# A change to a kernel

A Trainium2 kernel in raw Bass. Each change is traced through the code before it is run; then its result is given, and at the end why.

## The inputs

From the reference program:

~~~python
D_MODEL = 1024
BATCH = 1
SEQ = 1024
DEPTH = 2
GRID_W = 64
CTX_LEN = 256
HEAD_DIM = 64
N_FREQ = HEAD_DIM // 4
RET_HEADS = 4
SWA_Q_HEADS = 8
SWA_KV_HEADS = 2
GDN_HEADS = 4
RET_W = RET_HEADS * HEAD_DIM
SWA_W = SWA_Q_HEADS * HEAD_DIM
SWA_KV_W = SWA_KV_HEADS * HEAD_DIM
GDN_W = GDN_HEADS * HEAD_DIM
MIX_W = RET_W + SWA_W + GDN_W
IN_W = 4 * RET_W + SWA_W + 2 * SWA_KV_W + 4 * GDN_W + 4 * GDN_HEADS
WINDOW = 128
Q_BLOCK = 128
RET_CHUNK = 64
GDN_CHUNK = 64
CONV_W = 3
D_FF = ((8 * D_MODEL + 3 * 256 - 1) // (3 * 256)) * 256
ROPE_BASE = 10000.0
EPS = 1e-6
NEG_INF = -1e30
N_MOD = 6
kernel_name = 'hybrid_parallel_heads_dit_block'
_drawn_inputs = setup_inputs
def setup_inputs(seed: int = 0) -> dict:
    key = jax.random.key(seed)
    ks = jax.random.split(key, 20)
    def nrm(k, shape, scale):
        return jax.random.normal(k, shape, jnp.float32) * scale
    dt = jnp.exp(jax.random.uniform(ks[15], (DEPTH, 2, GDN_HEADS), jnp.float32,
                                    minval=np.log(1e-3), maxval=np.log(1e-1)))
    return {
        'x': nrm(ks[0], (BATCH, SEQ, D_MODEL), 1.0),
        'c': nrm(ks[1], (BATCH, D_MODEL), 1.0),
        'ctx': nrm(ks[2], (BATCH, CTX_LEN, D_MODEL), 1.0),
        'c_ctx': nrm(ks[3], (D_MODEL,), 1.0),
        'ada_w': nrm(ks[4], (DEPTH, D_MODEL, N_MOD * D_MODEL), 0.5 * D_MODEL ** -0.5),
        'ada_b': nrm(ks[5], (DEPTH, N_MOD * D_MODEL), 0.02),
        'norm_mix_w': 1.0 + nrm(ks[6], (DEPTH, D_MODEL), 0.02),
        'norm_ffn_w': 1.0 + nrm(ks[7], (DEPTH, D_MODEL), 0.02),
        'w_in': nrm(ks[8], (DEPTH, D_MODEL, IN_W), D_MODEL ** -0.5),
        'ret_rate': 5.0 + jnp.arange(RET_HEADS, dtype=jnp.float32) + nrm(ks[9], (DEPTH, 2, RET_HEADS), 0.1),
        'ret_norm_w': 1.0 + nrm(ks[10], (DEPTH, RET_W), 0.02),
        'swa_sinks': nrm(ks[11], (DEPTH, SWA_Q_HEADS), 1.0),
        'gdn_conv_w': nrm(ks[12], (DEPTH, CONV_W, 3 * GDN_W), CONV_W ** -0.5),
        'gdn_a_log': jnp.log(jax.random.uniform(ks[13], (DEPTH, 2, GDN_HEADS), jnp.float32,
                                                minval=1.0, maxval=16.0)),
        'gdn_dt_bias': dt + jnp.log(-jnp.expm1(-dt)),
        'gdn_norm_w': 1.0 + nrm(ks[14], (DEPTH, HEAD_DIM), 0.02),
        'w_out': nrm(ks[16], (DEPTH, MIX_W, D_MODEL), MIX_W ** -0.5),
        'w_ffn_in': nrm(ks[17], (DEPTH, D_MODEL, 2 * D_FF), D_MODEL ** -0.5),
        'w_ffn_out': nrm(ks[18], (DEPTH, D_FF, D_MODEL), D_FF ** -0.5),
        'final_norm_w': 1.0 + nrm(ks[19], (D_MODEL,), 0.02),
    }
def setup_inputs(seed=0):
    import zlib
    import numpy as np
    out = dict(_drawn_inputs(seed))
    spreads = {}
    factors = {'norm_mix_w': 7.427,
     'norm_ffn_w': 6.519,
     'ret_norm_w': 8.0,
     'swa_sinks': 8.0,
     'gdn_norm_w': 8.0,
     'final_norm_w': 2.833}
    for name, (base, spread) in spreads.items():
        noise = np.random.default_rng([zlib.crc32(name.encode()), seed]).standard_normal(out[name].shape)
        drawn = base * np.exp(spread * noise) if base else spread * noise
        out[name] = __import__('jax').numpy.asarray(drawn.astype(out[name].dtype))
    for name, factor in factors.items():
        out[name] = (out[name] * factor).astype(out[name].dtype)
    return out
~~~

## The kernel

This version passes the check below. Parts that the changes do not touch are left out, as marked.

~~~python
from contextlib import ExitStack
import numpy as np
import concourse.bass as bass
from concourse import mybir
ALU = mybir.AluOpType
ACT = mybir.ActivationFunctionType
AX = mybir.AxisListType
F32 = mybir.dt.float32
F32R = mybir.dt.float32r
P = 128
DM = 1024
KC = DM // P
CTX, LAT = 256, 1024
TOK = CTX + LAT
TILES = TOK // P
DEPTH = 2
HD = 64
RH, SH, GH = 4, 8, 4
IN_W = 2832
GROUPS, GW = 6, IN_W // 6
# ... lines 21 to 31 left out
ROWS = R0 + TOK + 3 + P
def row_of(t):
    return R0 + 1 + t * P + (t >= 2)
def token_slices(lo):
    full = [(0, 256), (256, 512), (768, 512)]
    return full if lo == 0 else full[1:]
class Stage:
    def __init__(self, nc, name):
        self.nc, self.name, self.sems = nc, name, []
# ... lines 41 to 43 left out
    def sb(self, name, shape, dt=F32):
        return self.mem.enter_context(self.nc.sbuf_tensor(f"{self.name}_{name}", shape, dt))
    def ps(self, name, shape, dt=F32):
        return self.mem.enter_context(self.nc.psum_tensor(f"{self.name}_{name}", shape, dt))
    def sem(self, name):
        s = self.mem.enter_context(self.nc.semaphore(f"{self.name}_{name}"))
        self.sems.append(s)
        return s
# ... lines 52 to 62 left out
        self.parts, self.cs, self.ada_w, self.ada_b, self.norms, self.ident, self.mods = parts, cs, ada_w, ada_b, norms, ident, mods
        self.turns = sum(n for layer, first, n in parts)
        self.halves = 2 * self.turns
# ... lines 66 to 70 left out
        self.bias, self.product = alloc("m_bias", [NM]), alloc("m_product", [NM, 2])
        self.scales = [(i, turn) for i, (layer, first, n) in enumerate(parts) for turn in (1, 4) if first <= turn < first + n]
        self.smalls = 16 * (1 + len(parts) + len(self.scales))
        self.nw = alloc("m_nw", [max(len(self.scales), 1), KC])
# ... lines 75 to 78 left out
        self.w_in = [st.sem(f"m_w_in{u}") for u in range(2)]
    def half_of(self, i):
        turn = i // 2
        for layer, first, n in self.parts:
# ... lines 83 to 87 left out
        at = 0
        for i, (layer, first, n) in enumerate(self.parts):
# ... lines 90 to 94 left out
        layer, col = self.half_of(i)
# ... lines 96 to 140 left out
        at = 0
        for i, (layer, first, n) in enumerate(self.parts):
# ... lines 143 to 186 left out
def normed(nc, st, x, scale, mod, shift0, lo, hi_t, lo_t, ones, eps, bufs=None, ms=None, x_landed=None):
    slices = token_slices(lo)
    if bufs is None:
        bufs = ([st.sb(f"sq{u}", [P, 512])[:] for u in range(2)], [st.sb(f"scaled{u}", [P, 512])[:] for u in range(2)],
                [st.sb(f"inv{s}", [P, n])[:] for s, (t0, n) in enumerate(slices)])
        ms = [st.ps(f"ms{s}", [P, 512]) for s in range(len(slices))]
    sq, scaled, inv = bufs
    squared, summed, rooted, inverted = st.sem("squared"), st.sem("summed"), st.sem("rooted"), st.sem("inverted")
    scaled_s, rounded, h_ready = st.sem("scaled"), st.sem("rounded"), st.sem("h_ready")
    def act_norm(act, between=None):
        def square(s, k):
            t0, n = slices[s]
            i = s * KC + k
            if x_landed is not None and k == 0:
                act.wait_ge(x_landed[s], 16)
            if i >= 2:
                act.wait_ge(summed, i - 1)
            act.activation(sq[i % 2][:, 0:n], x[:, k, t0:t0 + n], ACT.Square).then_inc(squared, 1)
# ... lines 205 to 225 left out
    def pe_sum(pe, s):
        t0, n = slices[s]
        for k in range(KC):
            pe.wait_ge(squared, s * KC + k + 1)
            pe.matmul(ms[s][:, 0:n], ones[:], sq[(s * KC + k) % 2][:, 0:n], start=(k == 0), stop=(k == KC - 1)).then_inc(summed, 1)
    def dve_norm(dve):
        def scale_one(i):
            s, k = i // KC, i % KC
            t0, n = slices[s]
            v = 1 if t0 < CTX else 0
            if k == 0:
                dve.wait_ge(rooted, s + 1)
                dve.reciprocal(inv[s], inv[s]).then_inc(inverted, 1)
                dve.wait_ge(inverted, s + 1)
            if i >= 2:
                dve.wait_ge(h_ready, i - 1)
            dve.scalar_tensor_tensor(scaled[i % 2][:, 0:n], x[:, k, t0:t0 + n], scale[:, k, v:v + 1], inv[s],
                                     ALU.mult, ALU.mult).then_inc(scaled_s, 1)
        def rest(i):
            s, k = i // KC, i % KC
            t0, n = slices[s]
            v = 1 if t0 < CTX else 0
            dve.wait_ge(rounded, i + 1)
            dve.scalar_tensor_tensor(lo_t[:, k, t0:t0 + n], scaled[i % 2][:, 0:n], mod[:, shift0 + k, v:v + 1],
                                     hi_t[:, k, t0:t0 + n].bitcast(F32), ALU.add, ALU.subtract).then_inc(h_ready, 1)
        parts = len(slices) * KC
        scale_one(0)
        for i in range(parts):
            if (i + 1) % KC == 0:
                rest(i)
                if i + 1 < parts:
                    scale_one(i + 1)
            else:
# ... lines 259 to 265 stand in the diff
        h_hi = st.sb("h_hi", [P, KC, TOK], F32R)
        h_lo = st.sb("h_lo", [P, KC, TOK], F32R)
        raw = st.sb("raw", [P, KC, GW])
        w_hi = st.sb("w_hi", [P, KC, GW], F32R)
        w_lo = st.sb("w_lo", [P, KC, GW], F32R)
# ... lines 271 to 302 stand in the diff
        ab = st.sb("ab", [P, TILES, 16])
        sm = st.sb("sm", [P, 3, 8])
        al, dtb = sm[:, 0, :], sm[:, 1, :]
# ... lines 306 to 310 left out
        w_landed = [st.sem(f"w_landed{k}") for k in range(KC)]
        w_rounded, w_split, w_used = st.sem("w_rounded"), st.sem("w_split"), st.sem("w_used")
        psum_done, copied_a, copied_d, stored = st.sem("psum_done"), st.sem("copied_a"), st.sem("copied_d"), [st.sem(f"stored{b}") for b in range(NO)]
# ... lines 314 to 340 left out
        NB = 2 * TILES * GH
# ... lines 342 to 344 left out
        prod = [xs(4), side[0:NB, 0:2048].rearrange("p (s c j) -> p s c j", s=2, c=32)]
# ... lines 346 to 361 left out
        with nc.Block() as block:
# ... lines 363 to 550 left out
                        pool.tensor_tensor(nk.rearrange("p (a h n) -> p a h n", a=2, h=4), over_dirs(kh), per_head(nt[:]), ALU.mult).then_inc(s["nk"], 1)
# ... lines 552 to 632 left out
                        dve.tensor_copy(gv, cv[:, 512:768]).then_inc(s["gv"], 1)
# ... lines 634 to 673 left out
                        split_lo(GROUPS - 1)
                    substitute(dve, 0, step)
            @block.tensor
            def _(pe):
# ... lines 678 to 690 stand in the diff
                            mm.then_inc(w_used, 1)
                    mm.then_inc(psum_done, 1)
                def part(phase, j):
                    def got(*names):
# ... lines 695 to 716 left out
                    if phase == 3:
# ... lines 718 to 722 left out
                        for odd, bank, name in ((0, b_h, "prod_e"), (1, b_k, "prod_o")):
                            for pair in range(2):
                                for c in range(2):
                                    d, i = slice(64 * odd, 64 * odd + 64), slice(64 * c, 64 * c + 64)
                                    for o, rhs in ((0, khT), (128, qhT)):
# ... lines 728 to 737 stand in the diff
                        part(phase, j)
class WeightUnits:
    def __init__(self, st, units):
        self.units = units
        self.raw = [st.sb(f"raw{u}", [P, DM]) for u in range(2)]
        self.hi = [st.sb(f"w_hi{u}", [P, DM], F32R) for u in range(2)]
        self.lo = [st.sb(f"w_lo{u}", [P, DM], F32R) for u in range(2)]
        self.landed = [st.sem(f"w_landed{u}") for u in range(2)]
        self.rounded = [st.sem(f"w_rounded{u}") for u in range(2)]
        self.ready = [st.sem(f"w_ready{u}") for u in range(2)]
        self.used = [st.sem(f"w_used{u}") for u in range(2)]
    def load_all(self, sp, turns):
        with sp.Fori(0, turns) as n:
            for u in range(2):
                sp.wait_ge(self.ready[u], n)
                sp.dma_start(self.raw[u][:], self.units[bass.ds(n * 2 + u, 1)].rearrange("a p n -> (a p) n")).then_inc(self.landed[u], 16)
    def round(self, act, u, n):
# ... lines 755 to 760 stand in the diff
def three_passes(pe, out, w_hi, w_lo, b_hi, b_lo, first, last, begun=None):
    mm = pe.matmul(out, w_hi, b_hi, start=first, stop=False)
    if begun is not None:
# ... lines 764 to 770 stand in the diff
    SETS = 8
    LAST, LSET = NFULL * TURNS, NFULL * SETS
    slices = token_slices(lo)
    with Stage(nc, f"ffn{layer}") as st:
        h_hi = st.sb("h_hi", [P, KC, TOK], F32R)
# ... lines 776 to 797 stand in the diff
                        mm = three_passes(pe, bank[u][s][:, 0:ln], w.hi[u][:, f], w.lo[u][:, f],
                                          h_hi[:, k, t0:t0 + ln], h_lo[:, k, t0:t0 + ln], k == 0, k == KC - 1,
                                          w.used[1 - u] if s == 0 and k == 0 else None)
                    mm.then_inc(full[u][s], 1)
        def act_up(act, j, c, n, b, before):
            for s, (t0, ln) in enumerate(slices):
                act.wait_ge(full[0][s], b + 1)
                act.wait_ge(free[1][s], b)
                act.activation(sil[:, t0:t0 + ln], bank[0][s][:, 0:ln], ACT.Silu).then_inc(free[0][s], 1)
            w.round(act, 0, n + 1)
            act.wait_ge(w.used[1], before + 1)
# ... lines 809 to 814 left out
            def rest(s):
                t0, ln = slices[s]
                dve.wait_ge(a_rounded, c * NS + s + 1)
                dve.tensor_tensor(a_lo[:, j, t0:t0 + ln], prod[:, t0:t0 + ln], a_hi[:, j, t0:t0 + ln].bitcast(F32),
                                  ALU.subtract).then_inc(a_ready, 1)
# ... lines 820 to 828 left out
        def pe_down(pe, n, b, js, each, c):
            pe.wait_ge(a_ready, (c - 1) * NS)
            for u in range(2):
                pe.wait_ge(w.ready[u], n + 1)
                wide = each * P
                for e in range(each):
                    i, use = e % 2, b + u * (each // 2) + e // 2
                    for s, (t0, ln) in enumerate(slices):
                        pe.wait_ge(free[i][s], use)
                        for j in range(js):
                            if j == js - 1:
                                pe.wait_ge(a_ready, (c - 1) * NS + s + 1)
                            f = slice(j * wide + e * P, j * wide + (e + 1) * P)
                            mm = three_passes(pe, bank[i][s][:, 0:ln], w.hi[u][:, f], w.lo[u][:, f],
# ... lines 843 to 849 stand in the diff
                    m = m0 + (u * each + e)
                    for s, (t0, ln) in enumerate(slices):
                        v = 1 if t0 < CTX else 0
                        dve.wait_ge(full[i][s], use + 1)
# ... lines 854 to 898 stand in the diff
                        pe_down(pe, g * TURNS + J + q, g * SETS + J + q * 2, J, 2, g * J + J)
                for j in range(REST):
                    pe_up(pe, LAST + j, LSET + j)
# ... lines 902 to 904 left out
T_W = 3072
F_RQ, F_RK = 0, 2
F_D, F_DN, F_RQD, F_GQD, F_GW = 4, 6, 0, 2, 4
F_N = F_D + 2 * F_DN
C_ID, C_LE, C_GE, C_GT, C_LT, C_C0, C_C1, C_DIST = range(8)
# ... lines 910 to 912 left out
    mats = [l == i, same & (l <= i), same & (l >= i), same & (l > i), same & (l < i),
            (l < 64) & (i >= 0), (l >= 64) & (i >= 0)]
    mats = [m.astype(np.float32) for m in mats] + [(i - l).astype(np.float32)]
    mats = np.stack(mats, 1)
    lc, ic = (np.arange(P) % 64)[:, None], np.arange(64)[None, :]
    tri = np.stack([lc <= ic, lc >= ic], 1).astype(np.float32)
# ... lines 919 to 924 left out
    for axis, at in enumerate((pos // 64, pos % 64)):
# ... lines 926 to 930 left out
def signals(st, names):
    return {n: st.sem(n) for n in names.split()}
# ... lines 933 to 947 left out
        b_y, b_g, b_u = [st.ps(f"b_{n}", [P, 512]) for n in "ygu"]
# ... lines 949 to 955 left out
        landed = [st.sem(f"landed{u}") for u in range(2)]
        zeroed = st.sem("zeroed")
        t_done, y_sum, y_out, g_sum, x_done = [st.sem(n) for n in ("t_done", "y_sum", "y_out", "g_sum", "x_done")]
        w_sum, u_sum, w_out, u_out, stored = [st.sem(n) for n in ("w_sum", "u_sum", "w_out", "u_out", "stored")]
# ... lines 960 to 965 left out
        ident = mats[:, C_ID, :]
# ... lines 967 to 1102 left out
                def first(t):
                    u = t % 2
                    act.wait_ge(s["turned_r"], t + 1)
                    if t >= 2:
                        act.wait_ge(o_feat[u], (t // 2) * 32)
                    act.activation(ft[u][:, 0:4, :].rearrange("p a n -> p (a n)"), b_r[:], ACT.Copy).then_inc(s["ftr"], 1)
                def second(t):
                    act.wait_ge(s["turned_q"], t + 1)
                    act.activation(swq[:, t].rearrange("p a n -> p (a n)"), b_q[:], ACT.Copy, scale=0.125).then_inc(s["sqT"], 1)
                    act.wait_ge(s["turned_k"], t + 1)
                    act.activation(swk[:, t * P:(t + 1) * P], b_k[:, 0:P], ACT.Copy).then_inc(s["skT"], 1)
# ... lines 1114 to 1227 left out
    def __init__(self, room, pack, feat, us):
        at = room.shape[1] - 3584
        cut = lambda lo, n: room[:, at + lo:at + lo + n]
        self.fd = cut(0, 1536).rearrange("p (d f n) -> p d f n", d=2, f=F_DN)
        self.kaz = [cut(1536 + 1024 * c, 1024).rearrange("p (d n) -> p d n", d=2) for c in range(2)]
        self.spare = [cut(lo, 512).rearrange("p (h n) -> p h n", h=4) for lo in (-1024, -512)]
        self.pack, self.feat = pack, feat
        self.loads = 16 * 6
# ... lines 1236 to 1253 left out
        S, Sg = st.sb("S", [P, 2, 2, P]), st.sb("Sg", [P, 2, 2, P])
# ... lines 1255 to 1258 left out
        far, keep, eg, kept = (st.sb(n, [P, 2, P]) for n in ("far", "keep", "eg", "kept"))
# ... lines 1260 to 1271 left out
        def tiles(eng, body):
            for t in range(TILES):
                body(t // 2, t % 2, t, 1 - t if t < 2 else TILES + 1 - t)
# ... lines 1275 to 1507 left out
        ident, edge = st.sb("ident", [P, P], F32R), st.sb("edge", [P, 2, P], F32R)
# ... lines 1509 to 1514 left out
        scale = st.sb("scale", [P, 4 * P])
        yf = [st.sb(f"yf{i}", [P, 4 * P]) for i in range(2)]
        b_s = [st.ps(f"b_s{i}", [P, 1024]) for i in range(2)]
        b_t0, b_t1, b_y, b_r = [st.ps(f"b_{n}", [P, 512]) for n in ("t0", "t1", "y", "r")]
# ... lines 1519 to 1654 left out
                dve.tensor_scalar(edge[:, 0, :], mats[:, C_DIST, :], 0.0, NEG, ALU.is_lt, ALU.mult).then_inc(s["ready"], 1)
                dve.tensor_scalar(edge[:, 1, :], mats[:, C_DIST, :], 0.0, NEG, ALU.is_gt, ALU.mult).then_inc(s["ready"], 1)
# ... lines 1657 to 1768 left out
def gated(nc, layer, t0, proj, norm_w, mats, o_ret, o_gdn, yr_hi, yr_lo, eps, beside):
    NG = (TILES - t0) // 2
    W = 2 * P
# ... lines 1772 to 1774 left out
    with Stage(nc, f"gate{layer}") as st:
        gin = yr_lo[:].bitcast(F32).rearrange("p a n -> p (a n)").rearrange("p (k b n) -> p k b n", k=10, b=2)
        nw = st.sb("nw", [P, 4])
        pick = st.sb("pick", [P, 2])
        sg = st.sb("sg", [P, 4, TOK])
        sq, yf = [[st.sb(f"{n}{u}", [P, 2, W]) for u in range(2)] for n in ("sq", "yf")]
        root, rstd = [[st.sb(f"{n}{u}", [P, 2, 2, 2]) for u in range(2)] for n in ("root", "rstd")]
        b_g, b_m, b_r = [[st.ps(f"b_{n}{i}", [P, 512]) for i in range(2)] for n in "gmr"]
# ... lines 1783 to 1789 left out
        with nc.Block() as block:
# ... lines 1791 to 1857 left out
                def square(k):
                    g, i = UNITS[k]
                    act.wait_ge(s["added"], k + 1)
                    if k >= 2:
                        act.wait_ge(s["summed"], k - 1)
                    act.activation(sq[k % 2][:], (o_ret, o_gdn)[i][:, 0, :, tokens(g)], ACT.Square).then_inc(s["squared"], 1)
# ... lines 1864 to 1885 left out
            def _(dve):
# ... lines 1887 to 1910 left out
                def rest(k):
                    g, i = UNITS[k]
                    dve.wait_ge(s["rounded"], k + 1)
                    dve.tensor_tensor(yr_lo[:, chunk[i]:chunk[i] + 2, tokens(g)], yf[k % 2][:], yr_hi[:, chunk[i]:chunk[i] + 2, tokens(g)].bitcast(F32),
                                      ALU.subtract).then_inc(s["split"], 1)
                invert(0)
                for k in range(NU):
                    if k + 1 < NU:
                        invert(k + 1)
                    norm(k)
                    gate(k)
# ... lines 1922 to 1928 stand in the diff
    with Stage(nc, f"mix{layer}") as st:
        w = WeightUnits(st, units)
        bank = [[st.ps(f"bank{u}{s}", [P, 512]) for s in range(NS)] for u in range(2)]
        full = [[st.sem(f"full{u}{s}") for s in range(NS)] for u in range(2)]
# ... lines 1933 to 1938 stand in the diff
                w.load_all(sp, TURNS)
            @block.gpsimd
            def _(pool):
                for u in range(2):
                    pool.wait_ge(w.landed[u], 16)
                    pool.sem_inc(weights_first, 1)
                for m in range(KC):
# ... lines 1946 to 1954 stand in the diff
                    for u in range(2):
                        pe.wait_ge(w.ready[u], n + 1)
                        for s, (t0, ln) in enumerate(slices):
                            pe.wait_ge(free[u][s], n)
# ... lines 1959 to 1963 left out
                            mm.then_inc(full[u][s], 1)
            @block.vector
            def _(dve):
                def add(m):
                    n, u = divmod(m, 2)
                    dve.wait_ge(x_in[m], 16)
                    for s, (t0, ln) in enumerate(slices):
                        v = 1 if t0 < CTX else 0
# ... lines 1972 to 1991 stand in the diff
                sp.dma_start(nw[:], norm_w).then_inc(s["set_in"], 16)
                for i in range(2 * KC):
                    sp.wait_ge(s["done"], i + 1)
                    at = slice((i // KC) * 512, (i // KC) * 512 + 512)
                    sp.dma_start(out[:, i % KC, at], y[:, i % KC, at]).then_inc(s["stored"], 16)
# ... lines 1997 to 2028 stand in the diff
        zero = st.sb("zero", [P, 768])
        loaded, zeroed, filled, stored = (st.sem(n) for n in ("loaded", "zeroed", "filled", "stored"))
        with nc.Block() as block:
            @block.sync
            def _(sp):
# ... lines 2034 to 2036 left out
                for dst in zeros:
                    sp.dma_start(dst, zero[0:dst.shape[0], 0:dst.shape[1]]).then_inc(stored, 16)
                sp.wait_ge(stored, 16 * len(zeros))
# ... lines 2040 to 2046 left out
def program(nc, x_in, cs, ada_w, ada_b, norm_mix, norm_ffn, w_in, small, sinks, conv_w, mix_norm, w_out, w_ffn,
            final_norm, mats_in, tri_in, ksteps_in, qsteps_in, rope, out):
    scratch = lambda name, shape: nc.dram_tensor(name, shape, F32, kind="Internal").ap()
    proj = scratch("proj", (ROWS, IN_W))
    pack = scratch("pack", (TILES, P, T_W))
    feat = scratch("feat", (TILES, P, F_N, P))
    diag = scratch("diag", (2, 4 * TILES, GH, 32, 32))
    inv = scratch("inv", (4 * TILES, GH, 2, 32, 32))
    tot = scratch("tot", (TILES, P, 16))
    x_mid = scratch("x_mid", (P, KC, TOK))
    us = scratch("us", (TILES, P, 512))
    with ExitStack() as mem:
        def sb(name, shape):
            return mem.enter_context(nc.sbuf_tensor(name, shape, F32))
        x = sb("x", [P, KC, TOK])
        mats, tri, ksteps, qsteps = sb("mats", [P, 8, P]), sb("tri", [P, 2, HD]), sb("ksteps", [P, 2]), sb("qsteps", [P, 2, P])
        ones, eps = sb("ones", [P, P]), sb("eps", [P, 1])
        mods = [(sb(f"mod{l}", [P, NMOD * KC, 2]), sb(f"amix{l}", [P, KC, 2]), sb(f"affn{l}", [P, KC, 2])) for l in range(DEPTH)]
        pads = [(P, P + 1), (R0 + 1 + CTX, R0 + 2 + CTX), (ROWS - P - 1, ROWS - P)]
        room = x[:].rearrange("p k n -> p (k n)")
        swq = room[:, 0:4 * TOK].rearrange("p (t c n) -> p t c n", t=TILES, c=4)
        swk = room[:, 4 * TOK:5 * TOK]
        x_landed = [mem.enter_context(nc.semaphore(f"x_landed{i}")) for i in range(len(token_slices(0)))]
# ... lines 2070 to 2082 stand in the diff
                    if name in apart:
                        return st.sb(name, [P] + shape)[:]
                    at = taken[0]
                    taken[0] = at + int(np.prod(shape))
                    flat = room[:, at:taken[0]]
# ... lines 2088 to 2092 left out
            with Stage(nc, f"o{layer}") as so:
                ys = [so.sb(f"ys_{n}", [P, 4, TOK], F32R) for n in ("hi", "lo")]
                with ExitStack() as first:
                    k_raw, q_first = [[first.enter_context(nc.sbuf_tensor(f"{n}{layer}{u}", [P, size], F32)) for u in range(2)] for n, size in (("k_raw", TOK), ("q_first", 4 * P))]
                    q_first = [q[:].rearrange("p (c n) -> p c n", c=4) for q in q_first]
                    meet(nc, layer, proj, rope, small, mats, ksteps, qsteps, pack, inv, feat, us, swq, swk, t0, k_raw, q_first)
                    window(nc, layer, t0, proj, swq, sinks, mats, *ys, k_raw, q_first, early)
                o_ret, o_gdn = so.sb("o_ret", [P, 2, 2, TOK]), so.sb("o_gdn", [P, 2, 2, TOK])
# ... lines 2101 to 2109 stand in the diff
        js = min(4, FC - j0)
        for j in range(j0, j0 + js):
            for half in range(2):
                c = w1[:, half * DFF + j * P:half * DFF + (j + 1) * P]
# ... lines 2114 to 2129 left out
    spread = lambda v: np.broadcast_to(v.reshape(1, -1), (P, v.size))
    mats, tri, ksteps, qsteps, rope = constants()
# ... lines 2132 to 2157 left out
~~~

## The check

Each version is built for the chip and then run in the instruction-level simulator with its race detector on. The run must end, and the outputs must be finite and agree with the reference within bounds. A version can fail by a data race, a semaphore race, a deadlock, NaN or inf, wrong values, a read of memory that it has not written, or a refusal by the build. The simulator fills memory that was never written with NaN and refuses most reads of bytes that still belong to an earlier tile. The race detector takes semaphore waits and drains, with what follows from them, as order. Queue order serves between TensorE's matmuls and transposes, except in the row-tile case below; on another engine it does not order a compute instruction's write after an earlier compute instruction's read, whatever the distance. It also counts as data races, when nothing orders them, two engines on one PSUM bank and 32-partition quadrant, reads included; two matmuls from different row tiles of one tiling mode into one bank and quadrant; and two Pool instructions in which different Q7 cores both read or both write the same 16 partitions, the cores being counted from each operand's start partition. A wait on an engine's compute instruction covers its earlier compute instructions. Most reads of SBUF or PSUM bytes last written under another tensor's name are refused, padding included.

## Change 1, to the kernel above

~~~diff
--- before.py
+++ after.py
@@ -259,7 +259,97 @@
                 scale_one(i + 1)
                 rest(i)
     return act_norm, pe_sum, dve_norm, h_ready
-def front(nc, layer, x, x_landed, x_copy, w_in, proj, mod, amix, ones, eps, conv_w, small, mats, tri, pack, feat, diag, inv, tot):
+def normed_from(nc, st, x, total, scale, mod, shift0, lo, hi_t, lo_t, ones, eps, ident, scaled, spread, sums):
+    slices = token_slices(lo)
+    root = st.sb("root", [P, TILES, 2])
+    summed, rooted, inverted, laid = st.sem("summed"), st.sem("rooted"), st.sem("inverted"), st.sem("laid")
+    scaled_s, rounded, h_ready, spread_s = st.sem("scaled"), st.sem("rounded"), st.sem("h_ready"), st.sem("spread")
+    warm = st.sb("warm", [P, 1])
+    tiles = lambda s: slice(slices[s][0] // P, (slices[s][0] + slices[s][1]) // P)
+    def pe_norm(pe):
+        def add_up(s):
+            for g in range(tiles(s).start, tiles(s).stop):
+                mm = pe.matmul(sums[:, 2 * g:2 * g + 2], total[:, g * P:(g + 1) * P], ones[:, 0:2], start=True, stop=True)
+            mm.then_inc(summed, 1)
+        def spread_out(s):
+            t0, n = slices[s]
+            pe.wait_ge(laid, s + 1)
+            pe.matmul(spread[s][:, 0:n], ones[:], total[:, t0:t0 + n], start=True, stop=True).then_inc(spread_s, 1)
+        add_up(0)
+        for s in range(1, len(slices)):
+            add_up(s)
+            spread_out(s - 1)
+        spread_out(len(slices) - 1)
+    def act_norm(act, first=None, second=None):
+        act.activation(warm[:], eps[:], ACT.Sqrt)
+        for s in range(len(slices)):
+            g = tiles(s)
+            act.wait_ge(summed, s + 1)
+            act.activation(root[:, g, :], sums[:, 2 * g.start:2 * g.stop].rearrange("p (g a) -> p g a", a=2), ACT.Sqrt, bias=eps[:]).then_inc(rooted, 1)
+        if first:
+            first(act)
+        for s, (t0, n) in enumerate(slices):
+            v = 1 if t0 < CTX else 0
+            for k in range(KC):
+                i = s * KC + k
+                act.wait_ge(scaled_s, i + 1)
+                act.activation(hi_t[:, k, t0:t0 + n], scaled[i % 2][:, 0:n], ACT.Identity, bias=mod[:, shift0 + k, v:v + 1]).then_inc(rounded, 1)
+            if s == 0 and second:
+                second(act)
+    def dve_norm(dve, first=None, second=None):
+        for s, (t0, n) in enumerate(slices):
+            g, each = tiles(s), [P, n // P, P]
+            dve.wait_ge(rooted, s + 1)
+            dve.reciprocal(root[:, g, :], root[:, g, :]).then_inc(inverted, 1)
+            dve.wait_ge(inverted, s + 1)
+            dve.scalar_tensor_tensor(total[:, t0:t0 + n].rearrange("p (g n) -> p g n", n=P), ident.unsqueeze(1).broadcast_to(each), float(DM),
+                                     root[:, g, 0:1].broadcast_to(each), ALU.mult, ALU.mult).then_inc(laid, 1)
+        if first:
+            first(dve)
+        def scale_one(i):
+            s, k = i // KC, i % KC
+            t0, n = slices[s]
+            v = 1 if t0 < CTX else 0
+            if k == 0:
+                dve.wait_ge(spread_s, s + 1)
+            if i >= 2:
+                dve.wait_ge(h_ready, i - 1)
+            dve.scalar_tensor_tensor(scaled[i % 2][:, 0:n], x[:, k, t0:t0 + n], scale[:, k, v:v + 1], spread[s][:, 0:n],
+                                     ALU.mult, ALU.mult).then_inc(scaled_s, 1)
+        parts = len(slices) * KC
+        scale_one(0)
+        for i in range(parts):
+            s, k = i // KC, i % KC
+            t0, n = slices[s]
+            v = 1 if t0 < CTX else 0
+            if i + 1 < parts:
+                scale_one(i + 1)
+            dve.wait_ge(rounded, i + 1)
+            dve.scalar_tensor_tensor(lo_t[:, k, t0:t0 + n], scaled[i % 2][:, 0:n], mod[:, shift0 + k, v:v + 1],
+                                     hi_t[:, k, t0:t0 + n].bitcast(F32), ALU.add, ALU.subtract).then_inc(h_ready, 1)
+            if i == KC - 1 and second:
+                second(dve)
+    return act_norm, pe_norm, dve_norm, h_ready
+class Squares:
+    def __init__(self, st, x, total, scratch, slices):
+        self.x, self.total, self.scratch, self.slices = x, total, scratch, slices
+        self.squared, self.gathered = st.sem("squared"), st.sem("gathered")
+    def square(self, act, m, s):
+        t0, n = self.slices[s]
+        i = m * len(self.slices) + s
+        j = i - len(self.slices)
+        if j >= 2:
+            act.wait_ge(self.gathered, j - 1)
+        to = self.total[:, t0:t0 + n] if m == 0 else self.scratch[j % 2][:, 0:n]
+        act.activation(to, self.x[:, m, t0:t0 + n], ACT.Square).then_inc(self.squared, 1)
+    def gather(self, dve, m, s):
+        t0, n = self.slices[s]
+        i = m * len(self.slices) + s
+        j = i - len(self.slices)
+        if m:
+            dve.wait_ge(self.squared, i + 1)
+            dve.tensor_tensor(self.total[:, t0:t0 + n], self.total[:, t0:t0 + n], self.scratch[j % 2][:, 0:n], ALU.add).then_inc(self.gathered, 1)
+def front(nc, layer, x, x_landed, x_copy, w_in, proj, mod, amix, ones, eps, conv_w, small, mats, tri, pack, feat, diag, inv, tot, total):
     with Stage(nc, f"frt{layer}") as st:
         SLOTS = GROUPS * TILES
         NA, NO = 3, 5
@@ -271,32 +361,36 @@
         out = st.sb("out", [P, NO, GW])
         acc = [st.ps(f"acc{b}", [P, 512]) for b in range(NA)]
         b_s, b_D, b_g, b_h, b_k = [st.ps(f"b_{n}", [P, 512]) for n in "sDghk"]
-        side = st.sb("side", [P, 3840])
+        side = st.sb("side", [P, 3840 - TOK])
+        kept = st.sb("kept", [P, TOK]) if total is None else total
         room = x[:].rearrange("p k n -> p (k n)")
-        taken = {"x": 0, "side": 0}
+        taken = {"x": 0, "side": 0, "kept": 0}
         def carve(where, shape):
             n = int(np.prod(shape))
             at = taken[where]
             taken[where] = at + n
-            flat = (room if where == "x" else side[:])[:, at:at + n]
+            flat = {"x": room, "side": side[:], "kept": kept[:]}[where][:, at:at + n]
             if len(shape) == 1:
                 return flat
             names = "abc"[:len(shape)]
             return flat.rearrange(f"p ({' '.join(names)}) -> p {' '.join(names)}", **dict(zip(names[:-1], shape[:-1])))
         slices = token_slices(0)
-        sq_n = [carve("side", [512]) for _ in range(2)]
         scaled_n = [carve("side", [512]) for _ in range(2)]
-        inv_n = [carve("side", [n]) for t0, n in slices]
-        taken["side"] = 0
-        act_norm, pe_sum, dve_norm, h_ready = normed(nc, st, x, amix, mod, 0, 0, h_hi, h_lo, ones, eps, (sq_n, scaled_n, inv_n), [b_s, b_D, b_g], x_landed)
+        if total is None:
+            sq_n = [carve("side", [512]) for _ in range(2)]
+            inv_n = [carve("kept", [n]) for t0, n in slices]
+            act_norm, pe_sum, dve_norm, h_ready = normed(nc, st, x, amix, mod, 0, 0, h_hi, h_lo, ones, eps, (sq_n, scaled_n, inv_n), [b_s, b_D, b_g], x_landed)
+        else:
+            act_norm, pe_norm, dve_norm, h_ready = normed_from(nc, st, x, kept, amix, mod, 0, 0, h_hi, h_lo, ones, eps, mats[:, C_ID, :], scaled_n, [b_s, b_D, b_g], b_h)
+        taken["side"] = taken["kept"] = 0
         pr, before, after = [[carve("x", [768]) for _ in range(2)] for _ in range(3)]
         cv, cw, sq = carve("x", [768]), carve("x", [3, 768]), carve("x", [512])
         gu, mb, e1 = (carve("x", [2, 4, 64]) for _ in range(3))
         kh, qh = carve("x", [256]), carve("x", [256])
         qg = carve("side", [2, 4, 64])
         khT, qhT = carve("side", [2, P]), carve("side", [2, P])
-        nk, lt = carve("side", [512]), carve("side", [8, 64])
-        gv = carve("side", [256])
+        nk, lt = carve("kept", [512]), carve("kept", [8, 64])
+        gv = carve("kept", [256])
         kt2, at2 = carve("side", [2, 256]), carve("side", [2, 256])
         gqd = carve("side", [2, 2, P])
         de = st.sb("de", [P, 2, 4, 64])
@@ -678,13 +772,14 @@
                 def project(q):
                     g, t = divmod(q, TILES)
                     tok = slice(t * P, (t + 1) * P)
-                    if g == 0:
-                        pe.wait_ge(h_ready, (1 + sum(t * P >= t0 + n for t0, n in slices)) * KC)
+                    at = sum(t * P >= t0 + n for t0, n in slices)
                     if q >= NA:
                         wait_copied(pe, q - NA)
                     for k in range(KC):
                         if t == 0:
                             pe.wait_ge(w_split, g * KC + k + 1)
+                        if g == 0:
+                            pe.wait_ge(h_ready, at * KC + k + 1)
                         for a, b, i in ((h_hi, w_hi, 0), (h_lo, w_hi, 1), (h_hi, w_lo, 2)):
                             mm = pe.matmul(acc[q % NA][:, 0:GW], a[:, k, tok], b[:, k, :], start=(k == 0 and i == 0), stop=(k == KC - 1 and i == 2))
                         if t == TILES - 1 and k < KC - 1:
@@ -728,10 +823,13 @@
                                         at = 256 * odd + o + 64 * pair
                                         mm = pe.matmul(bank[i, at:at + 64], khT[d, pair, i], rhs[d, pair, i], start=True, stop=True)
                             mm.then_inc(s[name], 1)
-                pe_sum(pe, 0)
-                pe_sum(pe, 1)
+                if total is None:
+                    pe_sum(pe, 0)
+                    pe_sum(pe, 1)
+                else:
+                    pe_norm(pe)
                 for q in range(SLOTS):
-                    if q == 2:
+                    if q == 2 and total is None:
                         pe_sum(pe, 2)
                     project(q)
                     for phase, j in phases(q):
@@ -755,6 +853,9 @@
         act.wait_ge(self.landed[u], n * 16 + 16)
         act.wait_ge(self.used[u], n + u)
         act.activation(self.hi[u][:], self.raw[u][:], ACT.Copy).then_inc(self.rounded[u], 1)
+    def round_first(self, act, u):
+        act.wait_ge(self.landed[u], 16)
+        act.activation(self.hi[u][:], self.raw[u][:], ACT.Copy).then_inc(self.rounded[u], 1)
     def rest(self, dve, u, n):
         dve.wait_ge(self.rounded[u], n + 1)
         dve.tensor_tensor(self.lo[u][:], self.raw[u][:], self.hi[u][:].bitcast(F32), ALU.subtract).then_inc(self.ready[u], 1)
@@ -764,7 +865,7 @@
         mm.then_inc(begun, 1)
     pe.matmul(out, w_hi, b_lo, start=False, stop=False)
     return pe.matmul(out, w_lo, b_hi, start=False, stop=last)
-def ffn(nc, layer, x, lo, units, mod, affn, ones, eps):
+def ffn(nc, layer, x, lo, units, mod, affn, ones, eps, ident, total):
     J = 4
     NFULL, REST = FC // J, FC % J
     TURNS = 6
@@ -776,22 +877,35 @@
         h_lo = st.sb("h_lo", [P, KC, TOK], F32R)
         a_hi = st.sb("a_hi", [P, J, TOK], F32R)
         a_lo = st.sb("a_lo", [P, J, TOK], F32R)
-        sil = st.sb("sil", [P, TOK])
+        sil = total
         prod = st.sb("prod", [P, TOK])
         bank = [[st.ps(f"bank{i}{s}", [P, 512]) for s in range(len(slices))] for i in range(2)]
-        bufs = ([st.sb(f"sq{u}", [P, 512])[:] for u in range(2)], [prod[:, 0:512], prod[:, 512:1024]],
-                [sil[:, t0:t0 + ln] for t0, ln in slices])
-        act_norm, pe_sum, dve_norm, h_ready = normed(nc, st, x, affn, mod, 3 * KC, lo, h_hi, h_lo, ones, eps, bufs, bank[1])
+        halves = [prod[:, 0:512], prod[:, 512:1024]]
+        act_norm, pe_norm, dve_norm, h_ready = normed_from(nc, st, x, total, affn, mod, 3 * KC, lo, h_hi, h_lo, ones, eps, ident, halves,
+                                                           bank[1], st.ps("sums", [P, 2 * TILES]))
+        squares = Squares(st, x, total, halves, slices)
         w = WeightUnits(st, units)
         full = [[st.sem(f"full{i}{s}") for s in range(len(slices))] for i in range(2)]
         free = [[st.sem(f"free{i}{s}") for s in range(len(slices))] for i in range(2)]
         a_rounded, a_ready = st.sem("a_rounded"), st.sem("a_ready")
         NS = len(slices)
+        def pe_first(pe):
+            for s, (t0, ln) in enumerate(slices):
+                for u in range(2):
+                    if s == 0:
+                        pe.wait_ge(w.ready[u], 1)
+                    for k in range(KC):
+                        if u == 0:
+                            pe.wait_ge(h_ready, s * KC + k + 1)
+                        f = slice(k * P, (k + 1) * P)
+                        begun = w.used[1] if u == 0 and s == 0 and k == 0 else w.used[0] if u == 1 and s == NS - 1 and k == 0 else None
+                        mm = three_passes(pe, bank[u][s][:, 0:ln], w.hi[u][:, f], w.lo[u][:, f],
+                                          h_hi[:, k, t0:t0 + ln], h_lo[:, k, t0:t0 + ln], k == 0, k == KC - 1, begun)
+                    mm.then_inc(full[u][s], 1)
         def pe_up(pe, n, b):
             for u in range(2):
                 pe.wait_ge(w.ready[u], n + 1)
                 for s, (t0, ln) in enumerate(slices):
-                    pe.wait_ge(h_ready, (s + 1) * KC)
                     pe.wait_ge(free[u][s], b)
                     for k in range(KC):
                         f = slice(k * P, (k + 1) * P)
@@ -843,7 +957,8 @@
                                               a_hi[:, j, t0:t0 + ln], a_lo[:, j, t0:t0 + ln], j == 0, j == js - 1,
                                               w.used[1 - u] if e == 0 and s == 0 and j == 0 else None)
                         mm.then_inc(full[i][s], 1)
-        def dve_down(dve, n, b, m0, each, more):
+        def dve_down(dve, n, b, m0, each, last):
+            behind = None
             for u in range(2):
                 for e in range(each):
                     i, use = e % 2, b + u * (each // 2) + e // 2
@@ -854,45 +969,59 @@
                         xs = x[:, bass.ds(m, 1), t0:t0 + ln].rearrange("p a n -> p (a n)")
                         dve.scalar_tensor_tensor(xs, bank[i][s][:, 0:ln], mod[:, bass.ds(m + 5 * KC, 1), v], xs,
                                                  ALU.mult, ALU.add).then_inc(free[i][s], 1)
-                if more:
+                        if last:
+                            if behind:
+                                squares.gather(dve, *behind)
+                            behind = (m, s)
+                if not last:
                     w.rest(dve, u, n + 1)
-        def act_down(act, n, more):
-            if more:
-                for u in range(2):
-                    w.round(act, u, n + 1)
+            if last:
+                squares.gather(dve, *behind)
+        def act_last(act, b, each):
+            for u in range(2):
+                for e in range(each):
+                    i, use = e % 2, b + u * (each // 2) + e // 2
+                    for s in range(NS):
+                        act.wait_ge(free[i][s], use + 1)
+                        squares.square(act, u * each + e, s)
+        def act_down(act, n):
+            for u in range(2):
+                w.round(act, u, n + 1)
         with nc.Block() as block:
             @block.sync
             def _(sp):
                 w.load_all(sp, LAST + REST + 1)
             @block.scalar
             def _(act):
-                act_norm(act, between=lambda act: w.round(act, 0, 0))
-                w.round(act, 1, 0)
+                act_norm(act, first=lambda act: w.round_first(act, 0), second=lambda act: w.round_first(act, 1))
                 with act.Fori(0, NFULL) as g:
                     with act.Fori(0, J) as j:
                         act_up(act, bass.ds(j, 1), g * J + j, g * TURNS + j, g * SETS + j, g * TURNS)
                     with act.Fori(0, 2) as q:
-                        act_down(act, g * TURNS + J + q, True)
+                        act_down(act, g * TURNS + J + q)
                 for j in range(REST):
                     act_up(act, bass.ds(j, 1), NFULL * J + j, LAST + j, LSET + j, LAST)
+                act_last(act, LSET + REST, 4)
             @block.vector
             def _(dve):
-                w.rest(dve, 0, 0)
-                dve_norm(dve)
-                w.rest(dve, 1, 0)
+                dve_norm(dve, first=lambda dve: w.rest(dve, 0, 0), second=lambda dve: w.rest(dve, 1, 0))
                 with dve.Fori(0, NFULL) as g:
                     with dve.Fori(0, J) as j:
                         dve_up(dve, bass.ds(j, 1), g * J + j, g * TURNS + j, g * SETS + j)
                     with dve.Fori(0, 2) as q:
-                        dve_down(dve, g * TURNS + J + q, g * SETS + J + q * 2, q * 4, 2, True)
+                        dve_down(dve, g * TURNS + J + q, g * SETS + J + q * 2, q * 4, 2, False)
                 for j in range(REST):
                     dve_up(dve, bass.ds(j, 1), NFULL * J + j, LAST + j, LSET + j)
-                dve_down(dve, LAST + REST, LSET + REST, 0, 4, False)
+                dve_down(dve, LAST + REST, LSET + REST, 0, 4, True)
             @block.tensor
             def _(pe):
-                for i in range(NS):
-                    pe_sum(pe, i)
-                with pe.Fori(0, NFULL) as g:
+                pe_norm(pe)
+                pe_first(pe)
+                with pe.Fori(1, J) as j:
+                    pe_up(pe, j, j)
+                with pe.Fori(0, 2) as q:
+                    pe_down(pe, J + q, J + q * 2, J, 2, J)
+                with pe.Fori(1, NFULL) as g:
                     with pe.Fori(0, J) as j:
                         pe_up(pe, g * TURNS + j, g * SETS + j)
                     with pe.Fori(0, 2) as q:
@@ -1922,7 +2051,7 @@
                     if k:
                         rest(k - 1)
                 rest(NU - 1)
-def mixed(nc, layer, lo, x, x_copy, units, mod, ys, yr):
+def mixed(nc, layer, lo, x, x_copy, units, mod, ys, yr, total):
     chunk = lambda half, k: ys[half][:, k - 2] if 2 <= k < 6 else yr[half][:, k % 6 + (2 if k >= 6 else 0)]
     slices = token_slices(lo)
     NS, TURNS = len(slices), KC // 2
@@ -1933,6 +2062,7 @@
         free = [[st.sem(f"free{u}{s}") for s in range(NS)] for u in range(2)]
         x_in = [st.sem(f"x_in{m}") for m in range(KC)]
         weights_first = st.sem("weights_first")
+        squares = Squares(st, x, total, [st.sb(f"sq{i}", [P, 512])[:] for i in range(2)], slices)
         with nc.Block() as block:
             @block.sync
             def _(sp):
@@ -1946,9 +2076,14 @@
                     pool.dma_start(x[:, m, lo:TOK], x_copy[:, m, lo:TOK]).then_inc(x_in[m], 16)
             @block.scalar
             def _(act):
-                with act.Fori(0, TURNS) as n:
-                    for u in range(2):
-                        w.round(act, u, n)
+                for u in range(2):
+                    w.round(act, u, 0)
+                for m in range(KC):
+                    for s in range(NS):
+                        act.wait_ge(free[m % 2][s], m // 2 + 1)
+                        squares.square(act, m, s)
+                    if m + 2 < KC:
+                        w.round(act, m % 2, m // 2 + 1)
             @block.tensor
             def _(pe):
                 with pe.Fori(0, TURNS) as n:
@@ -1972,20 +2107,23 @@
                         dve.wait_ge(full[u][s], n + 1)
                         dve.scalar_tensor_tensor(x[:, m, t0:t0 + ln], bank[u][s][:, 0:ln], mod[:, 2 * KC + m, v:v + 1], x[:, m, t0:t0 + ln],
                                                  ALU.mult, ALU.add).then_inc(free[u][s], 1)
+                        squares.gather(dve, m, s)
                 for u in range(2):
                     w.rest(dve, u, 0)
                 for m in range(KC):
                     add(m)
                     if m + 2 < KC:
                         w.rest(dve, m % 2, m // 2 + 1)
-def final(nc, x, norm_w, out, ones, eps):
+def final(nc, x, norm_w, out, ones, eps, ident, total):
+    slices = token_slices(CTX)
     with Stage(nc, "fin") as st:
         nw = st.sb("nw", [P, KC])
-        sq = [st.sb(f"sq{i}", [P, 512]) for i in range(2)]
-        root, inv = st.sb("root", [P, 512]), [st.sb(f"inv{i}", [P, 512]) for i in range(2)]
         y = st.sb("y", [P, KC, LAT])
-        ms = [st.ps(f"ms{s}", [P, 512]) for s in range(2)]
-        s = signals(st, "set_in squared summed rooted inverted done stored")
+        root, warm = st.sb("root", [P, TILES, 2]), st.sb("warm", [P, 1])
+        sums = st.ps("sums", [P, 2 * TILES])
+        spread = [st.ps(f"spread{s}", [P, 512]) for s in range(2)]
+        s = signals(st, "set_in summed rooted inverted laid spread done stored")
+        tiles = lambda i: slice(slices[i][0] // P, (slices[i][0] + slices[i][1]) // P)
         with nc.Block() as block:
             @block.sync
             def _(sp):
@@ -1997,32 +2135,35 @@
                 sp.wait_ge(s["stored"], 2 * KC * 16)
             @block.scalar
             def _(act):
-                for sl in range(2):
-                    t = CTX + 512 * sl
-                    for k in range(KC):
-                        i = sl * KC + k
-                        if i >= 2:
-                            act.wait_ge(s["summed"], i - 1)
-                        act.activation(sq[i % 2][:], x[:, k, t:t + 512], ACT.Square).then_inc(s["squared"], 1)
-                    act.wait_ge(s["summed"], (sl + 1) * KC)
-                    if sl:
-                        act.wait_ge(s["inverted"], 1)
-                    act.activation(root[:], ms[sl][:], ACT.Sqrt, bias=eps[:]).then_inc(s["rooted"], 1)
+                act.activation(warm[:], eps[:], ACT.Sqrt)
+                for i in range(2):
+                    g = tiles(i)
+                    act.wait_ge(s["summed"], i + 1)
+                    act.activation(root[:, g, :], sums[:, 2 * g.start:2 * g.stop].rearrange("p (g a) -> p g a", a=2), ACT.Sqrt,
+                                   bias=eps[:]).then_inc(s["rooted"], 1)
             @block.tensor
             def _(pe):
-                for i in range(2 * KC):
-                    pe.wait_ge(s["squared"], i + 1)
-                    pe.matmul(ms[i // KC][:], ones[:], sq[i % 2][:], start=(i % KC == 0), stop=(i % KC == KC - 1)).then_inc(s["summed"], 1)
+                for i in range(2):
+                    for g in range(tiles(i).start, tiles(i).stop):
+                        mm = pe.matmul(sums[:, 2 * g:2 * g + 2], total[:, g * P:(g + 1) * P], ones[:, 0:2], start=True, stop=True)
+                    mm.then_inc(s["summed"], 1)
+                for i, (t0, n) in enumerate(slices):
+                    pe.wait_ge(s["laid"], i + 1)
+                    pe.matmul(spread[i][:], ones[:], total[:, t0:t0 + n], start=True, stop=True).then_inc(s["spread"], 1)
             @block.vector
             def _(dve):
+                for i, (t0, n) in enumerate(slices):
+                    g, each = tiles(i), [P, n // P, P]
+                    dve.wait_ge(s["rooted"], i + 1)
+                    dve.reciprocal(root[:, g, :], root[:, g, :]).then_inc(s["inverted"], 1)
+                    dve.wait_ge(s["inverted"], i + 1)
+                    dve.scalar_tensor_tensor(total[:, t0:t0 + n].rearrange("p (g n) -> p g n", n=P), ident.unsqueeze(1).broadcast_to(each), float(DM),
+                                             root[:, g, 0:1].broadcast_to(each), ALU.mult, ALU.mult).then_inc(s["laid"], 1)
                 dve.wait_ge(s["set_in"], 16)
-                for sl in range(2):
-                    t = CTX + 512 * sl
-                    dve.wait_ge(s["rooted"], sl + 1)
-                    dve.reciprocal(inv[sl][:], root[:]).then_inc(s["inverted"], 1)
-                    dve.wait_ge(s["inverted"], sl + 1)
+                for i, (t0, n) in enumerate(slices):
+                    dve.wait_ge(s["spread"], i + 1)
                     for k in range(KC):
-                        dve.scalar_tensor_tensor(y[:, k, sl * 512:sl * 512 + 512], x[:, k, t:t + 512], nw[:, k:k + 1], inv[sl][:],
+                        dve.scalar_tensor_tensor(y[:, k, i * 512:i * 512 + 512], x[:, k, t0:t0 + n], nw[:, k:k + 1], spread[i][:],
                                                  ALU.mult, ALU.mult).then_inc(s["done"], 1)
 def begin(nc, loads, zeros, fills):
     with Stage(nc, "begin") as st:
@@ -2070,13 +2211,15 @@
         begin(nc, [(mats[:], mats_in), (tri[:], tri_in), (ksteps[:], ksteps_in), (qsteps[:], qsteps_in)],
               [proj[a:b, G_Q:G_Q + 768] for a, b in pads],
               [(ones[:], 1.0 / DM), (eps[:], EPS)])
+        total, held = None, ExitStack()
         for layer in range(DEPTH):
             lo = 0 if layer < DEPTH - 1 else CTX
             t0 = lo // P
             mod, amix, affn = mods[layer]
             if layer == 0:
                 modulation(nc, [(0, 0, 2)], cs, ada_w, ada_b, (norm_mix, norm_ffn), mats[:, C_ID, :], mods, x, x_in, x_landed)
-            front(nc, layer, x, None if layer else x_landed, x_mid if layer else None, w_in, proj, mod, amix, ones, eps, conv_w, small, mats, tri, pack, feat, diag, inv, tot)
+            front(nc, layer, x, None if layer else x_landed, x_mid if layer else None, w_in, proj, mod, amix, ones, eps, conv_w, small, mats, tri, pack, feat, diag, inv, tot, total)
+            held.close()
             def beside(st, parts, apart=()):
                 taken = [0]
                 def alloc(name, shape):
@@ -2101,9 +2244,11 @@
                 scan(nc, layer, pack, feat, tot, us, small, mats, o_ret, o_gdn, lambda st: beside(st, beside_scan(layer), ("m_w1",)), early)
                 yr = [so.sb(f"yr_{n}", [P, 4, TOK], F32R) for n in ("hi", "lo")]
                 gated(nc, layer, t0, proj, mix_norm, mats, o_ret, o_gdn, *yr, eps, lambda st: beside(st, beside_gate(layer)))
-                mixed(nc, layer, lo, x, x_mid if layer else x_in, w_out[layer], mod, ys, yr)
-            ffn(nc, layer, x, lo, w_ffn[layer], mod, affn, ones, eps)
-        final(nc, x, final_norm, out, ones, eps)
+                total = held.enter_context(nc.sbuf_tensor(f"total{layer}", [P, TOK], F32, side="right"))[:]
+                mixed(nc, layer, lo, x, x_mid if layer else x_in, w_out[layer], mod, ys, yr, total)
+            ffn(nc, layer, x, lo, w_ffn[layer], mod, affn, ones, eps, mats[:, C_ID, :], total)
+        final(nc, x, final_norm, out, ones, eps, mats[:, C_ID, :], total)
+        held.close()
 def ffn_units(w1, w2):
     units = []
     for j0 in range(0, FC, 4):
~~~

### Trace

1. Hunks, in order.
- `normed_from`: new; touches `total`, `root`, `warm`, `sums` (one PSUM tensor), `spread` banks and eight semaphores.
- `Squares`: ACT squares into `total` or two scratch halves; DVE adds them.
- `front`: `side` shrinks to 2560 words; `kept` of 1280 words is `total` when it exists; `b_h` serves as `sums`.
- `project`: waits on `h_ready` per k.
- `round_first`: waits on `landed` only.
- `ffn`: `sil = total`, scaled halves in `prod`, `sums` as a seventh PSUM tensor, new `pe_first`, and squares in the last down turn.
- `mixed`: a `Squares` object and an unrolled ACT loop.
- `final`: rewritten around `sums`, `root` and `spread`.
- `program`: `total{layer}` on the right side, held in `held`.

2. Carving in `front`. Kept: nk 512 + lt 512 + gv 256 = 1280 = TOK. Side: qg 512 + khT 256 + qhT 256 + kt2 512 + at2 512 + gqd 512 = 2560 = 3840 - 1280. During layer 0's norm, sq and scaled take 2048 of `side`, and inv takes 256 + 512 + 512 = 1280 of `kept`. All fit. `prod` uses `side[0:NB, 0:2048]`, inside 2560.

3. Space. In `mixed`: x 40 KiB, ys 40, o_ret and o_gdn 40, yr 40, weights 24, total 5, sq 4, which is 193 KiB plus about 8 of constants, against roughly 208. In `ffn`, 4 KiB of sq leaves and `total` replaces `sil`. PSUM in `ffn` is 6 banks plus `sums`, 7 of 8; `final` has 3. These fit.

4. Does `Squares` order its read-modify-write of `total` in `mixed`? With NS=3, the square at i=3 (j=0) writes scratch[0], and gather waits `squared >= 4`. For j=2, ACT waits `gathered >= 1`, so scratch[0] has been read. Gather j reads what gather j-NS wrote; ACT's square j waited for `gathered >= j-1`, covering gathers up to j-2, and NS is 3 or 2. So DVE's own read-after-write is covered through ACT. The m=0 value of `total` is covered by `squared`. Every slice from `lo` is written before any read.

5. Can ACT and DVE block each other in `mixed`? ACT after m=0 runs `round(0,1)`, waiting `used[0] >= 1`, which PE gives on starting u=1 of turn 0. DVE's `gather(1,s)` needs ACT past that round, and PE does not need the gather to start u=1. For `round(1,1)`, `used[1] >= 2` comes when PE begins unit 0 of turn 1, which needs `ready[0] >= 2` from DVE's rest after `add(0)`. The increment inside the left-out PE lines is not visible; the chain closes if it is the same `used[1 - u]` idiom as in `ffn`.

6. Arithmetic of `normed_from`. `sums` gets total-tile.T @ ones[:,0:2], with ones = 1/DM, so each partition is a token holding its mean square. ACT takes the root with eps, DVE the reciprocal, and `total` becomes a diagonal of DM × inv. `ones`.T @ diagonal gives inv[token] on all partitions. That is right. DVE overwrites slice s of `total` only after `rooted >= s+1`, which follows `summed >= s+1`, so PE has read it.

7. What orders the accesses to the `sums` bank? First use is `ffn` of layer 0, slices (0,256), (256,512), (768,512). It has 20 fp32 columns, 80 bytes, so everything lies in a single 2 KiB bank across all 128 partitions. PE runs `add_up(0)`: g=0,1 write columns 0:4, and the g=1 matmul increments `summed` to 1. PE next runs `add_up(1)`: g=2..5 write columns 4:12, with no wait in front. Only then comes `spread_out(0)` with `pe.wait_ge(laid, s + 1)`.

8. ACT meanwhile does `act.wait_ge(summed, s + 1)` with s=0, so it is released at 1, and reads `sums[:, 0:4]` for the root. PE's writes to columns 4:12 are after the increment ACT waited on, and PE has waited for nothing from ACT. Nothing orders the pair. Different columns do not help: the Trainium skill's PSUM page says any two of these engines on the same bank and quadrant collide even at disjoint columns, and asks for semaphores by bank × quadrant. The check counts precisely this as a data race.

9. Middle trip: PE waits `laid >= 1` before `spread_out(0)`. That follows `rooted >= 1`, so `add_up(2)` is ordered after ACT's read for s=0. But ACT's read for s=1 is released by `summed >= 2`, and after `spread_out(0)` PE runs `add_up(2)` on the same bank without waiting for `rooted >= 2`. A second unordered pair. The last trip has no later writer.

10. `final` repeats it: PE writes `sums` for g=2..5, increments, then writes g=6..9 with no wait, while ACT reads columns 4:12 after `summed >= 1`. `front` at layer 1 does so in `b_h`.

11. Does `warm` or anything earlier on ACT force an order? `act.activation(warm[:], eps[:], ACT.Sqrt)` signals nothing. No.

12. Other places. `pe_first` writes `bank[1][s]`, which is `spread[s]`; by u=1 PE has waited `h_ready >= s*KC + 8`, so DVE has finished reading the bank. `used[0]` rises on u=1, s=NS-1, after the last unit-0 pass of every slice. DVE's `second` at i=7 waits on ACT's `round_first(1)`, which follows eight `scaled_s`, already issued. In `act_last`, ACT writes `prod` halves after `free`, which follows DVE's waits on `a_rounded`, so the earlier ACT reads are covered. No deadlock appears.

13. Weighing: the build and layer 0's front and mix look sound. The first fault expected is in `ffn0`, ACT reading `sums` against PE's `add_up(1)`, unordered on every schedule. Values would probably be right, so the forecast is a reported PSUM bank race.

Verdict before the run: it fails with a data race (chance of passing: 8 in 100).

### Result

The version failed with a data race.

~~~text
PsumBankConflict: PSUM bank conflict (core 0): Activation READ(ffn0_sums) and the earlier PE WRITE(ffn0_sums) both use PSUM bank 6, partitions 0-31, and nothing orders them: the earlier instruction is PE instruction #5092 and engine Activation is only synchronized with PE instructions through #5088.
Prior Instruction I-13265 :  PE Matmult out=[dt.float32@ffn0_sums_set+10:[[20, 128], [1, 2]]] in=[dt.float32@ones_set:[[128, 128], [1, 2]], dt.float32@total0_set+640:[[1280, 128], [1, 128]]] start_tensor_calc=True stop_tensor_calc=True tile_size=(128, 128) tile_position=(0, 0)  update:S[ffn0_summed]++1
Current Instruction I-12465 : ACT Activation wait:S[ffn0_summed]>=1 out=[dt.float32@ffn0_root_set:[[20, 128], [1, 4]]] in=[dt.float32@ffn0_sums_set:[[20, 128], [1, 4]], dt.float32@eps_set:[[1, 128], [1, 1]], 1, 0] func=ActivationFunctionType.Sqrt  update:S[ffn0_rooted]++1
~~~

## Trying a fix

Steps 7 and 8 found it: PE instruction #5092 writes `ffn0_sums` columns 10:12 in `add_up(1)`, while Activation, synchronized through #5088, reads 0:4 in bank 6. Steps 9 and 10 name the siblings. PE must wait for `rooted`. Separately, `prod` reuse gets a wait on `h_ready`.

~~~diff
--- before.py
+++ after.py
@@ -278,4 +278,5 @@
         add_up(0)
         for s in range(1, len(slices)):
+            pe.wait_ge(rooted, s)
             add_up(s)
             spread_out(s - 1)
@@ -1006,4 +1007,5 @@
             def _(dve):
                 dve_norm(dve, first=lambda dve: w.rest(dve, 0, 0), second=lambda dve: w.rest(dve, 1, 0))
+                dve.wait_ge(h_ready, NS * KC)
                 with dve.Fori(0, NFULL) as g:
                     with dve.Fori(0, J) as j:
@@ -2145,4 +2147,6 @@
             def _(pe):
                 for i in range(2):
+                    if i:
+                        pe.wait_ge(s["rooted"], i)
                     for g in range(tiles(i).start, tiles(i).stop):
                         mm = pe.matmul(sums[:, 2 * g:2 * g + 2], total[:, g * P:(g + 1) * P], ones[:, 0:2], start=True, stop=True)
~~~

ACT posts `rooted` s without needing later sums, so the PE waits order each read without a cycle. `pe_first` now fills `bank[1][0]` after only 8 counts of `h_ready`; waiting for `NS * KC` covers the last `scaled` reads of `prod` before `dve_up` overwrites it, and all those increments are issued before it. No space changes. Left-out waits and reuse in `front` are the remaining risk. Chance of passing: 77 in 100.

The patched version passed the check.

The run confirms that the two `rooted` waits close the race, in the shared `normed_from` and in `final`; the patched version was not run on a chip. This cures the fault. It gives up the overlap of a later group's matmuls with ACT's earlier read. The wait on `h_ready` in `ffn` rests on a guess at the left-out lines of `dve_up`; no run tested it alone or shows it was needed.

## Why change 1 failed

The columns are disjoint. The deciding rule, in the check's text and on the PSUM page of the Trainium skill, goes by bank and 32-partition quadrant, not by address.

Before the change, `normed` in `ffn` kept each slice's sum in its own bank, `ms[s]`, so the matmuls of the next slice wrote another bank than the one whose finished sum ACT read. `final` did the same with `ms[sl]`. One packed `sums` tensor took that separation away.

The results on a chip could be wrong: the skill page reports PSUM_COLLISION and mostly wrong data for colliding readers. Whether these short streams would overlap in time was not run.

The trace in hindsight. The forecast was right. Steps 7 and 8 decided it, and they hold. Step 5 rested on left-out PE lines of `mixed` and said so; the patched version keeps those lines and passes, which settles that doubt for the simulator, as it does the space sums of step 3 and the `Squares` order of step 4. The further pairs in step 9 (`add_up(2)` against the s = 1 read) and step 10 (`final`, and `front` at layer 1 in `b_h`) were not reported, since the run names the `ffn0` pair; they follow from the same code, and the patched version orders all of them. Step 12 did not look at the reuse of `prod` by `dve_up` after `pe_first`; the patch added a wait there.

To carry over. When a change packs several small matmul results into one PSUM bank and signals them in groups, check that no later group's matmul can write a 32-partition quadrant of that bank while another engine reads an earlier group in the same quadrant. Disjoint columns do not separate them.
